# A change to a kernel

A Trainium2 kernel in Tile. Each change is traced through the code before it is run; then its result is given, and at the end why.

## The inputs

From the reference program:

~~~python
D_MODEL = 1024
BATCH = 1
SEQ = 512
DEPTH = 1
HEAD_DIM = 64
N_FOX_HEADS = 8
N_NSA_HEADS = 8
N_NSA_KV = 2
NSA_GROUP = N_NSA_HEADS // N_NSA_KV
FOX_WIDTH = N_FOX_HEADS * HEAD_DIM
NSA_WIDTH = N_NSA_HEADS * HEAD_DIM
MIX_WIDTH = FOX_WIDTH + NSA_WIDTH
KV_WIDTH = N_NSA_KV * HEAD_DIM
CMP_LEN = 32
CMP_STRIDE = 16
CMP_HIDDEN = 256
SEL_LEN = 64
SEL_TOPK = 16
WINDOW = 512
Q_BLOCK = 128
SEL_Q_BLOCK = 64
D_FF = 4 * D_MODEL
ROPE_THETA = 10000.0
EPS = 1e-6
NEG = -1e30
FORCE_BONUS = 1e4
IN_SIZES = [FOX_WIDTH, FOX_WIDTH, FOX_WIDTH, N_FOX_HEADS,
            NSA_WIDTH,
            KV_WIDTH, KV_WIDTH,
            KV_WIDTH, KV_WIDTH,
            KV_WIDTH, KV_WIDTH,
            3 * N_NSA_HEADS]
N_IN = sum(IN_SIZES)
kernel_name = "hymba_fox_nsa_hybrid_layer"
_drawn_inputs = setup_inputs
def setup_inputs(seed: int = 0) -> dict:
    key = jax.random.key(seed)
    ks = jax.random.split(key, 24)
    nrm = lambda k, shape, fan: jax.random.normal(k, shape, jnp.float32) * (fan ** -0.5)
    gain = lambda k, shape: 1.0 + 0.02 * jax.random.normal(k, shape, jnp.float32)
    small = lambda k, shape: 0.01 * jax.random.normal(k, shape, jnp.float32)
    L = DEPTH
    return {
        "x": jax.random.normal(ks[0], (BATCH, SEQ, D_MODEL), jnp.float32),
        "g_attn": gain(ks[1], (L, D_MODEL)),
        "w_in": nrm(ks[2], (L, D_MODEL, N_IN), D_MODEL),
        "b_f": jax.random.uniform(ks[3], (L, N_FOX_HEADS), jnp.float32, 1.0, 5.0),
        "b_gate": small(ks[4], (L, 3 * N_NSA_HEADS)),
        "cmpk_pe": 0.1 * jax.random.normal(ks[5], (L, CMP_LEN, HEAD_DIM), jnp.float32),
        "cmpk_w1": nrm(ks[6], (L, CMP_LEN * HEAD_DIM, CMP_HIDDEN), CMP_LEN * HEAD_DIM),
        "cmpk_b1": small(ks[7], (L, CMP_HIDDEN)),
        "cmpk_w2": nrm(ks[8], (L, CMP_HIDDEN, HEAD_DIM), CMP_HIDDEN),
        "cmpk_b2": small(ks[9], (L, HEAD_DIM)),
        "cmpv_pe": 0.1 * jax.random.normal(ks[10], (L, CMP_LEN, HEAD_DIM), jnp.float32),
        "cmpv_w1": nrm(ks[11], (L, CMP_LEN * HEAD_DIM, CMP_HIDDEN), CMP_LEN * HEAD_DIM),
        "cmpv_b1": small(ks[12], (L, CMP_HIDDEN)),
        "cmpv_w2": nrm(ks[13], (L, CMP_HIDDEN, HEAD_DIM), CMP_HIDDEN),
        "cmpv_b2": small(ks[14], (L, HEAD_DIM)),
        "g_fox": gain(ks[15], (L, FOX_WIDTH)),
        "g_nsa": gain(ks[16], (L, NSA_WIDTH)),
        "w_out": nrm(ks[17], (L, MIX_WIDTH, D_MODEL), MIX_WIDTH),
        "g_mlp": gain(ks[18], (L, D_MODEL)),
        "w_up": nrm(ks[19], (L, D_MODEL, D_FF), D_MODEL),
        "w_down": nrm(ks[20], (L, D_FF, D_MODEL), D_FF),
        "g_final": gain(ks[21], (D_MODEL,)),
    }
def setup_inputs(seed=0):
    import zlib
    import numpy as np
    out = dict(_drawn_inputs(seed))
    spreads = {}
    factors = {'b_gate': 22.968,
     'cmpk_pe': 4.236,
     'cmpk_b1': 29.959,
     'cmpk_b2': 22.641,
     'cmpv_b1': 7.964,
     'cmpv_b2': 4.281,
     'g_fox': 70.728,
     'g_nsa': 72.661,
     'g_mlp': 14.045,
     'g_final': 21.904}
    for name, (base, spread) in spreads.items():
        noise = np.random.default_rng([zlib.crc32(name.encode()), seed]).standard_normal(out[name].shape)
        drawn = base * np.exp(spread * noise) if base else spread * noise
        out[name] = __import__('jax').numpy.asarray(drawn.astype(out[name].dtype))
    for name, factor in factors.items():
        out[name] = (out[name] * factor).astype(out[name].dtype)
    return out
~~~

## The kernel

This version passes the check below. Parts that the changes do not touch are left out, as marked.

~~~python
import math
from collections import deque
from contextlib import ExitStack
import numpy as np
import concourse.bass as bass
import concourse.tile as tile
from concourse import mybir
F32 = mybir.dt.float32
F32R = mybir.dt.float32r
AF = mybir.ActivationFunctionType
ALU = mybir.AluOpType
P = 128
D = 1024
S = 512
NT = 4
NK = 8
DH = 64
NSTK = 20
NWARM = 10
ON_POOL = {5, 8, 11, 14, 17} | set(range(22, 34))
BIG = 1e30
EPS = 1e-6
GELU_C = math.sqrt(2.0 / math.pi)
C_GA, C_GM, C_GF, C_GN, C_BFG, C_PEK, C_PEV, C_SEL = 0, 8, 16, 20, 24, 25, 41, 57
C_ID = 72
C_MASK = C_ID + 128
C_MC = C_MASK + 512
C_CQ = C_MC + 128
C_CK = C_CQ + 512
C_CC = C_CK + 512
C_B1 = C_CC + 128
C_B2 = C_B1 + 512
C_W2 = C_B2 + 128
C_END = C_W2 + 256
def hybrid_layer(tc, x, xT, wp, wfg, cst, gfin, out):
    nc = tc.nc
    uid = [0]
    def nm(s):
        uid[0] += 1
        return f"{s}_{uid[0]}"
    def f32(ap):
        return ap.bitcast(F32)
    stacks = {}
    def open_pool(name, side, **kw):
        stacks[name] = ExitStack()
        return stacks[name].enter_context(tc.tile_pool(name=name, bufs=1, side=side, reuse_waits="tile", **kw))
    def close_pool(*names):
        for n in names:
            stacks.pop(n).close()
    order = tc.manual_schedule(engines={mybir.EngineType.PE})
    order.__enter__()
    nc.scalar.preload_act_table_set("natural_log_exp_and_others")
# ... lines 53 to 59 left out
    psp = psum.enter_context(tc.tile_pool(name="psp", bufs=1, space=bass.MemoryType.PSUM))
    n_banks = {"S": 2, "T": 2, "O": 2, "acc": 2}
    def stk(n, dt=F32R):
        return pp.tile([P, S], dt, tag="stk", name=nm(n), bufs=NSTK)
    def big(n, dt=F32R):
        return xp.tile([P, 8, S], dt, tag="big", name=nm(n), bufs=2)
    def t6(n, shape, dt=F32):
        return atp.tile(shape, dt, tag="t6", name=nm(n), bufs=4)
    def t8(n, dt=F32R):
        return atp.tile([P, 4, S], dt, tag="t8", name=nm(n), bufs=2)
    def w2k(n, dt=F32):
        return atp.tile([P, S], dt, tag="w2", name=nm(n), bufs=4)
    def bank(tag):
        return psp.tile([P, 512], F32, tag=tag, name=nm(tag), bufs=n_banks[tag])
    def sub(eng, o, a, b):
        eng.tensor_tensor(o, a, b, op=ALU.subtract)
    next_piece = [0]
    class Ring:
        def __init__(self, pool, nh, nr):
            self.pool, self.nh, self.nr, self.queue = pool, nh, nr, deque()
        def load(self, parts=1, before=None):
            i = next_piece[0]
            next_piece[0] += 1
            raw = self.pool.tile([P, 1024], F32, tag="wr", name=nm("wr"), bufs=self.nr)
            hi = self.pool.tile([P, 1024], F32R, tag="wh", name=nm("wh"), bufs=self.nh)
            lo = self.pool.tile([P, 1024], F32R, tag="wl", name=nm("wl"), bufs=self.nh)
            for k in range(parts):
                if before is not None:
                    before(k)
                c = slice(k * 1024 // parts, (k + 1) * 1024 // parts)
                nc.sync.dma_start(raw[:, c], wp[i, :, c])
                nc.scalar.activation(hi[:, c], raw[:, c], AF.Copy)
                sub(nc.gpsimd if i in ON_POOL else nc.vector, lo[:, c], raw[:, c], f32(hi[:, c]))
            return hi, lo
        def piece(self):
            if not self.queue:
                self.ahead()
            return self.queue.popleft()
        def ahead(self, n=1):
            for _ in range(n):
                self.queue.append(self.load())
    ring = Ring(rp, 3, 2)
    def mm3(ps, lh, ll, rh, rl, first, last):
        nc.tensor.matmul(ps, lh, rh, start=first, stop=False)
        nc.tensor.matmul(ps, ll, rh, start=False, stop=False)
        nc.tensor.matmul(ps, lh, rl, start=False, stop=last)
    def rsqrt(ss, scale, n, rname):
        v = cp.tile([P, n], F32, tag=f"rv{n}", name=nm("rv"), bufs=2)
        r = cp.tile([P, n], F32, tag=rname, name=nm(rname))
        t = cp.tile([P, n], F32, tag=f"rt{n}", name=nm("rt"), bufs=2)
        nc.vector.tensor_scalar(v, ss, scale, EPS, op0=ALU.mult, op1=ALU.add)
        nc.scalar.activation(t, v, AF.Ln)
        nc.scalar.activation(r, t, AF.Exp, scale=-0.5)
        nc.vector.tensor_mul(t, r, r)
        nc.vector.tensor_mul(t, t, v)
        nc.vector.tensor_scalar(t, t, -0.5, 1.5, op0=ALU.mult, op1=ALU.add)
        nc.vector.tensor_mul(r, r, t)
        return r
    warm = w2k("warm")[:, 0:P]
    nc.gpsimd.memset(warm, 0.0)
    ps = bank("acc")
    for _ in range(NWARM):
        nc.tensor.matmul(ps[:, 0:P], warm, warm, start=True, stop=True)
    c1 = cp.tile([P, C_ID], F32, name="c1")
# ... lines 124 to 127 left out
    pek, pev = c1[:, C_PEK:C_PEK + 16], c1[:, C_PEV:C_PEV + 16]
    xh, xl = big("xh"), big("xl")
    def load_x(k0, n):
        raw = t6("xr", [P, 2, S])
        nc.sync.dma_start(raw[:, 0:n, :], xT[:, k0:k0 + n, :])
        for k in range(n):
            kt = k0 + k
            nc.scalar.activation(xh[:, kt, :], raw[:, k, :], AF.Copy, scale=ga[:, kt:kt + 1])
            nc.vector.scalar_tensor_tensor(xl[:, kt, :], raw[:, k, :], ga[:, kt:kt + 1], f32(xh[:, kt, :]),
                                           op0=ALU.mult, op1=ALU.subtract)
    def natural_group(tags, first=False, between=None):
        banks = [bank(t) for t in tags]
        for m in range(4):
            if first and m == 0:
                wh, wl = ring.load(parts=2, before=lambda k: load_x(k, 1))
            else:
                if first:
                    load_x(2 * m, 2)
                wh, wl = ring.piece()
            if not first:
                ring.ahead()
            for k in range(2):
                kt = 2 * m + k
                for tb in range(NT):
                    tok = slice(tb * P, tb * P + P)
                    cols = slice(k * 512, k * 512 + 512)
                    mm3(banks[tb], xh[:, kt, tok], xl[:, kt, tok], wh[:, cols], wl[:, cols], kt == 0, kt == 7)
            if between is not None:
                between(m)
        return banks
    def trans_unit(ps, wh, wl, m, kts=range(NK)):
        for kt in kts:
            cols = slice(kt * m, kt * m + m)
            mm3(ps, wh[:, cols], wl[:, cols], xh[:, kt, :], xl[:, kt, :], kt == 0, kt == 7)
    q_banks = natural_group(["S", "S", "O", "O"], first=True)
    c2 = cp.tile([P, C_CQ - C_ID], F32, name="c2")
# ... lines 164 to 169 left out
    ssx = cp.tile([P, NT], F32, name="ssx")
    for tb in range(NT):
# ... lines 172 to 175 left out
    rb = xp.tile([P, S], F32, name="rb")
# ... lines 177 to 181 left out
    def rope(outt, ps, tab, tb, nh, dup=False):
# ... lines 183 to 193 left out
        nc.gpsimd.tensor_tensor(outt, t1, t2, op=ALU.add)
    def q_stack(A, B, src, eng=None):
        nc.scalar.activation(A[0:64, :], src[0:64, :], AF.Copy)
        nc.scalar.activation(B[64:128, :], src[64:128, :], AF.Copy)
        sub(eng or nc.vector, A[64:128, :], src[0:64, :], f32(A[0:64, :]))
        sub(eng or nc.vector, B[0:64, :], src[64:128, :], f32(B[64:128, :]))
    qn = t8("qn", F32).rearrange("p t (h d) -> p t h d", d=64)
    for tb in range(NT):
        rope(qn[:, tb], q_banks[tb], cq, tb, 8)
    QS = [stk("qs") for h in range(8)]
    def norm_row():
        ps = bank("T")
        for tb in range(NT):
            nc.tensor.transpose(ps[:, tb * P:tb * P + P], r1[:, tb:tb + 1].to_broadcast([P, P]), ident)
        nc.scalar.activation(rb, ps, AF.Copy)
    c3 = t6("c3", [P, C_END - C_CC])
    nc.sync.dma_start(c3, cst[:, C_CC:C_END])
    def cc(a, n):
        return c3[:, a - C_CC:a - C_CC + n]
    raw = rp.tile([P, 1024], F32, tag="wr", name=nm("wr"), bufs=2)[:, 0:256].rearrange("p (k c) -> p k c", k=NK)
# ... lines 214 to 217 left out
    XX = []
# ... lines 219 to 221 left out
        ps = bank(("acc", "T")[i])
# ... lines 223 to 233 left out
    def q_trans(m):
        for pr in (2 * m, 2 * m + 1):
            ps = bank("T")
            for tb in range(NT):
                nc.tensor.transpose(ps[:, tb * P:tb * P + P], qn[:, tb, 2 * pr:2 * pr + 2, :].rearrange("p h d -> p (h d)"), ident)
            q_stack(QS[2 * pr], QS[2 * pr + 1], ps)
    psfg = bank("acc")
    for kt in range(NK):
# ... lines 242 to 249 left out
    nc.scalar.activation(zl, zfg, AF.Exp, scale=-1.0)
    gt = cp.tile([P, NT, 24], F32, name="gt")
    def gate_trans():
        pg = bank("S")
        for tb in range(NT):
            nc.tensor.transpose(pg[:, tb * 32:tb * 32 + 32], zl[:, tb * P:tb * P + P], ident[0:32, 0:32])
        pgv = pg[:, 0:128].rearrange("p (t j) -> p t j", t=NT)
        nc.vector.tensor_scalar(gt, pgv[:, :, 8:32], 1e38, 1.0, op0=ALU.min, op1=ALU.add)
        nc.vector.reciprocal(gt, gt)
    cs = cp.tile([64, S], F32R, name="cs")
    az = w2k("az")[0:8, :]
    ones = cp.tile([8, 1], F32, name="ones")
# ... lines 262 to 264 left out
    nc.scalar.activation(az, az, AF.Exp, scale=-1.0)
    nc.scalar.activation(az, az, AF.Ln, bias=1.0)
    nc.vector.scalar_tensor_tensor(az, zf, 0.0, az, op0=ALU.min, op1=ALU.subtract)
    cf = w2k("cf")[0:64, :]
    nc.gpsimd.memset(cf, 0.0)
    nc.vector.tensor_tensor_scan(out=cf[0:8, :], data0=ones.to_broadcast([8, S]), data1=az, initial=0.0, op0=ALU.mult, op1=ALU.add)
    nc.scalar.activation(cs, cf, AF.Copy)
    nc.vector.tensor_sub(cs[32:40, :], cf[0:8, :], f32(cs[0:8, :]))
    hbu = stk("hbu", F32)
    hb, hu = hbu[:, 0:256], hbu[:, 256:512]
    def cmp_in(which):
# ... lines 276 to 278 left out
        t = XX[which]
        nc.gpsimd.memset(xf[:, :, :, 31:32], 0.0)
        for g in range(2):
            src = bass.AP(tensor=t.tensor, offset=t[:, g, 0:1].offset, ap=[list(t.ap[0]), [1, 16], [8, 31]])
            nc.vector.tensor_tensor(xf[:, :, g, 0:31], src, pe.unsqueeze(2).to_broadcast([P, 16, 31]), op=ALU.add)
        xv = xf.rearrange("p l g n -> p l (g n)")
        nc.scalar.activation(ch[:, :, 0:64], xv, AF.Copy)
        sub(nc.vector, ch[:, :, 64:128], xv, f32(ch[:, :, 0:64]))
        return ch
    CH = [cmp_in(0)]
    cbank = {}
    def cmp_first(m):
        which = m // 2
        if m % 2 == 0:
            cbank[which] = bank("acc")
        ps = cbank[which][:, 0:256]
        for a in range(2):
            wh, wl = ring.piece()
            ring.ahead()
            for k in range(4):
                kt = 8 * (m % 2) + 4 * a + k
# ... lines 300 to 302 left out
        if m % 2 == 1:
            hs = hb[64 * which:64 * which + 64, :]
            t = w2k("hl")[0:64, 0:256]
            nc.scalar.activation(t, ps[64:128, :], AF.Copy)
            nc.vector.tensor_tensor(t, ps[0:64, :], t, op=ALU.add)
            nc.vector.tensor_tensor(hs, t, cc(C_B1 + 256 * which, 256)[0:64, :], op=ALU.add)
    def with_kv(m):
        if m < 2:
            q_trans(m)
        if m == 1:
            CH.append(cmp_in(1))
        cmp_first(m)
    kv_banks = natural_group(["S", "S", "O", "O"], between=with_kv)
    kn = t8("kn", F32).rearrange("p t (h a d) -> p t h a d", a=2, d=64)
    VN = pp.tile([P, NT, 4, P], F32R, name="VN")
    for tb in range(NT):
        rope(kn[:, tb], kv_banks[tb], ck, tb, 4, dup=True)
        v = kv_banks[tb][:, 256:512].rearrange("p (h d) -> p h d", d=64)
        nc.scalar.activation(VN[:, tb, :, 0:64], v, AF.Copy, scale=r1[:, tb:tb + 1])
        nc.vector.scalar_tensor_tensor(VN[:, tb, :, 64:128], v, r1[:, tb:tb + 1], f32(VN[:, tb, :, 0:64]),
                                       op0=ALU.mult, op1=ALU.subtract)
    nc.vector.tensor_mul(hu, hb, hb)
    nc.vector.scalar_tensor_tensor(hu, hu, 1.0 / 0.044715, hb, op0=ALU.add, op1=ALU.mult)
    nc.scalar.activation(hu, hu, AF.Exp, scale=-2.0 * GELU_C * 0.044715)
    nc.vector.tensor_scalar(hu, hu, 1e38, 1.0, op0=ALU.min, op1=ALU.add)
    nc.vector.reciprocal(hu, hu)
    nc.vector.tensor_mul(hb, hb, hu)
    w2hl = stk("w2hl").rearrange("p (a k d) -> p a k d", a=2, k=4)
    w2h, w2l = w2hl[:, 0], w2hl[:, 1]
    w2v = cc(C_W2, 256).rearrange("p (k d) -> p k d", k=4)
    nc.scalar.activation(w2h, w2v, AF.Copy)
    sub(nc.gpsimd, w2l, w2v, f32(w2h))
    KC = pp.tile([P, 2, 64], F32R, name="KC")
    VC = pp.tile([P, 2, P], F32R, name="VC")
    hh = pp.tile([P, 2, 64], F32R, name="hh")
    hl = pp.tile([P, 2, 64], F32R, name="hl")
    vhh, vhl = [stk(n).rearrange("p (k g h n) -> p k g h n", k=2, g=2, h=4) for n in ("vhh", "vhl")]
    cmps = {}
    def cmp_hidden():
        pt = bank("S")
        for k in range(2):
            nc.tensor.transpose(pt[:, P * k:P * k + P], hb[:, P * k:P * k + P], ident)
        ptv = pt[:, 0:256].rearrange("p (k w j) -> p k w j", k=2, w=2)
        nc.scalar.activation(hh, ptv[:, :, 0, :], AF.Copy)
        nc.vector.tensor_sub(hl, ptv[:, :, 0, :], f32(hh))
        for k in range(2):
            v = ptv[:, k, 1, :].rearrange("p (g n) -> p g n", g=2).unsqueeze(2).to_broadcast([P, 2, 4, 32])
            nc.scalar.activation(vhh[:, k], v, AF.Copy)
            nc.vector.tensor_sub(vhl[:, k], v, f32(vhh[:, k]))
    def cmp_second():
        pk = bank("S")
        for k in range(2):
            mm3(pk[0:64, 0:64], hh[:, k, :], hl[:, k, :], w2h[:, k, :], w2l[:, k, :], k == 0, k == 1)
        for g in range(2):
            for k in range(2):
                mm3(pk[:, 64 + 64 * g:128 + 64 * g], vhh[:, k, g].rearrange("p h n -> p (h n)"),
                    vhl[:, k, g].rearrange("p h n -> p (h n)"), w2h[:, 2 + k, :], w2l[:, 2 + k, :], k == 0, k == 1)
        kt_ = w2k("kcn")
        kc, kr, k2 = [kt_[0:64, 64 * i:64 * i + 64] for i in range(3)]
        kd = kt_[0:64, 256:384].rearrange("p (a d) -> p a d", a=2)
        vf = kt_[:, 384:512].rearrange("p (g d) -> p g d", g=2)
        nc.vector.tensor_tensor(kc, pk[0:64, 0:64], cc(C_B2, 64)[0:64, :], op=ALU.add)
        nc.vector.tensor_tensor(vf, pk[:, 64:192].rearrange("p (g d) -> p g d", g=2),
                                cc(C_B2 + 64, 64).unsqueeze(1).to_broadcast([P, 2, 64]), op=ALU.add)
        tab = cc(C_CC, 128)[0:64, :]
        nc.vector.tensor_mul(kr, kc, tab[:, 0:64])
        nc.vector.tensor_mul(k2[:, 0:32], kc[:, 32:64], tab[:, 64:96])
        nc.vector.tensor_mul(k2[:, 32:64], kc[:, 0:32], tab[:, 96:128])
        nc.vector.tensor_tensor(kd, kr.unsqueeze(1).to_broadcast([64, 2, 64]), k2.unsqueeze(1).to_broadcast([64, 2, 64]), op=ALU.add)
        nc.scalar.activation(VC[:, :, 0:64], vf, AF.Copy)
        nc.vector.tensor_sub(VC[:, :, 64:128], vf, f32(VC[:, :, 0:64]))
        cmps["kd"] = kd
    def cmp_keys():
        pt2 = bank("S")
        nc.tensor.transpose(pt2[:, 0:64], cmps["kd"].rearrange("p a d -> p (a d)"), ident[0:64, 0:64])
        pv = pt2[:, 0:64].rearrange("p (g n) -> p g n", g=2)
        nc.scalar.activation(KC[:, :, 0:32], pv, AF.Copy)
        nc.vector.tensor_sub(KC[:, :, 32:64], pv, f32(KC[:, :, 0:32]))
    KH = [stk("kh") for i in range(4)]
    KL = [stk("kl") for i in range(4)]
    def k_trans(i):
        ps = bank("S")
        for tb in range(NT):
            nc.tensor.transpose(ps[:, tb * P:tb * P + P], kn[:, tb, i].rearrange("p a d -> p (a d)"), ident)
        nc.scalar.activation(KH[i], ps, AF.Copy)
        nc.vector.tensor_sub(KL[i], ps, f32(KH[i]))
    def with_vf(m):
        if m == 1:
            gate_trans()
            cmp_hidden()
        if m == 2:
            cmp_second()
            k_trans(0)
            k_trans(1)
        if m == 3:
            cmp_keys()
            k_trans(2)
            k_trans(3)
    VF = fvp.tile([P, NT, 8, P], F32R, name="VF")
    vf_banks = natural_group(["T", "T", "acc", "acc"], between=with_vf)
    for tb in (3, 0, 1, 2):
        v = vf_banks[tb].rearrange("p (h d) -> p h d", d=64)
        nc.scalar.activation(VF[:, tb, :, 0:64], v, AF.Copy, scale=r1[:, tb:tb + 1])
        nc.vector.scalar_tensor_tensor(VF[:, tb, :, 64:128], v, r1[:, tb:tb + 1], f32(VF[:, tb, :, 0:64]),
                                       op0=ALU.mult, op1=ALU.subtract)
    def cmp_scores(g):
        pc = []
        for qq in range(2):
            ps = bank("S")
            for a in range(2):
                qb = 2 * qq + a
                for h in range(4):
                    c = (a * 4 + h) * 64
                    nc.tensor.matmul(ps[:, c:c + 64], QS[4 * g + h][:, qb * P:qb * P + P], KC[:, g, :],
                                     start=True, stop=True)
            pv = ps.rearrange("p (a h j n) -> p a h j n", a=2, h=4, j=2)
            s = w2k("cs")[:, 0:256].rearrange("p (a h n) -> p a h n", a=2, h=4)
            for a in range(2):
                nc.vector.tensor_tensor(s[:, a], pv[:, a, :, 0, :], mc[:, 2 * qq + a, :].unsqueeze(1).to_broadcast([P, 4, 32]), op=ALU.add)
                nc.vector.tensor_tensor(s[:, a], pv[:, a, :, 1, :], s[:, a], op=ALU.add)
            m = cp.tile([P, 8], F32, tag="cm", name=nm("cm"), bufs=2)
            sv = s.rearrange("p a h n -> p (a h) n")
            nc.vector.tensor_reduce(m, sv, axis=mybir.AxisListType.X, op=ALU.min)
            nc.vector.tensor_scalar(m, m, 1e20, None, op0=ALU.min)
            nc.vector.tensor_tensor(sv, sv, m.unsqueeze(2).to_broadcast([P, 8, 32]), op=ALU.subtract)
            nc.scalar.activation(s, s, AF.Exp, scale=-1.0)
            pc.append((s, sv, m))
        return pc
    def cmp_norm(g, pc):
        for qq, (s, sv, m) in enumerate(pc):
            nc.vector.tensor_reduce(m, sv, axis=mybir.AxisListType.X, op=ALU.add)
            nc.vector.tensor_scalar(m, m, 0.5, None, op0=ALU.max)
            nc.vector.reciprocal(m, m)
            gv = gt[:, 2 * qq:2 * qq + 2, 12 * g:12 * g + 12].rearrange("p a (h c) -> p a h c", c=3)[:, :, :, 0]
            mv = m.rearrange("p (a h) -> p a h", a=2)
            nc.vector.tensor_tensor(mv, mv, gv, op=ALU.mult)
            nc.vector.tensor_tensor(sv, sv, m.unsqueeze(2).to_broadcast([P, 8, 32]), op=ALU.mult)
    def cmp_trans(pc):
        pt = bank("T")
        for qb in range(NT):
            nc.tensor.transpose(pt[:, qb * P:qb * P + P], pc[qb // 2][0][:, qb % 2].rearrange("p h n -> p (h n)"), ident)
        ch = stk("pch")
        cl = stk("pcl")
        nc.scalar.activation(ch, pt, AF.Copy)
        nc.vector.tensor_sub(cl, pt, f32(ch))
        return ch, cl
    cmp_p, cmp_t, o_bank = {}, {}, {}
    class Job:
        def __init__(self, q, kh, kl, v, bias, gate):
            self.q, self.q2, self.kh, self.kl, self.v, self.bias, self.gate = q, q, kh, kl, v, bias, gate
        def score(self, i):
            w = P * (i + 1)
            if i == 0:
                self.ps, self.p, self.st = [], [], []
            if i != 1:
                self.sb = bank("S")
            ps = self.sb[:, P:P + w] if i == 1 else self.sb[:, 0:w]
            qs = slice(i * P, i * P + P)
            nc.tensor.matmul(ps, self.q[:, qs], self.kh[:, 0:w], start=True, stop=False)
            nc.tensor.matmul(ps, self.q2[:, qs], self.kl[:, 0:w], start=False, stop=True)
            self.ps.append(ps)
        def soft(self, i):
            self.p.append(atp.tile([P, P * (i + 1)], F32, tag=f"sp{i}", name=nm("sp"), bufs=2))
            self.st.append(atp.tile([P, 3], F32, tag="st", name=nm("st"), bufs=16))
            m, den = self.st[i][:, 0:1], self.st[i][:, 1:2]
            nc.vector.tensor_tensor_reduce(out=self.p[i], in0=self.ps[i], in1=self.bias(i), scale=1.0, scalar=1e35,
                                           op0=ALU.add, op1=ALU.min, accum_out=m)
            nc.scalar.activation(self.p[i], self.p[i], AF.Exp, bias=m, scale=-1.0, accum_out=den)
        def norm(self, i):
            den, rs = self.st[i][:, 1:2], self.st[i][:, 2:3]
            nc.vector.reciprocal(rs, den)
            g = 1.0 if self.gate is None else self.gate(i)
            nc.gpsimd.tensor_scalar(self.p[i], self.p[i], rs, g, op0=ALU.mult, op1=ALU.mult)
        def trans(self, i):
            if i == 0:
                self.th = t6("pth", [P, 13 * P], F32R)
                self.tl = t6("ptl", [P, 13 * P], F32R)
                self.pt = []
            n = i + 1
            if i != 1:
                self.tb = bank("T")
            pt = self.tb[:, P:3 * P] if i == 1 else self.tb[:, 0:P * n]
            for j in range(n):
                nc.tensor.transpose(pt[:, j * P:j * P + P], self.p[i][:, j * P:j * P + P], ident)
            self.pt.append(pt.rearrange("p (n c) -> p n c", n=n))
        def blocks(self, t, i):
            if i == 0:
                return t[:, 0:P].unsqueeze(1)
            return bass.AP(tensor=t.tensor, offset=t[:, i * P:i * P + 1].offset,
                           ap=[list(t.ap[0]), [3 * P, i + 1], [1, P]])
        def hi(self, i):
            nc.scalar.activation(self.blocks(self.th, i), self.pt[i], AF.Copy)
        def lo(self, i):
            sub(nc.vector, self.blocks(self.tl, i), self.pt[i], self.blocks(f32(self.th[:, :]), i))
        def pv(self, o, part, first, last):
            t = (self.th, self.tl)[part]
            for j in range(NT):
                nc.tensor.matmul(o[:, j * P:S], self.v(j), t[:, 4 * j * P:(3 * j + NT) * P],
                                 start=first and part == 0 and j == 0, stop=last and part == 1 and j == NT - 1)
    class Out:
        def __init__(self, y, g):
            self.y, self.g, self.acc = y, g, None
        def copy(self, h, o):
            self.t = w2k("ot")[0:64, :]
            nc.scalar.activation(self.t, o[64:128, :], AF.Copy)
        def add(self, h, o):
            if h % 2 == 0:
                self.o = w2k("oo")
            r = slice(64 * (h % 2), 64 * (h % 2) + 64)
            nc.vector.tensor_tensor(self.o[r, :], o[0:64, :], self.t, op=ALU.add)
        def pair(self, h):
            pr = h // 2
            g = self.g[:, pr:pr + 1]
            nc.scalar.activation(self.y[0][:, pr, :], self.o, AF.Copy, scale=g)
            t = w2k("sq")
            nc.scalar.activation(t, self.o, AF.Square)
            nc.vector.scalar_tensor_tensor(self.y[1][:, pr, :], self.o, g, f32(self.y[0][:, pr, :]),
                                           op0=ALU.mult, op1=ALU.subtract)
            if self.acc is not None:
                (nc.vector if pr == 3 else nc.gpsimd).tensor_tensor(t, t, self.acc, op=ALU.add)
            self.acc = t
        def head(self, h, o):
            self.copy(h, o)
            self.add(h, o)
            if h % 2 == 1:
                self.pair(h)
        def r(self, rname):
            ps = bank("T")
            for tb in range(NT):
                nc.tensor.matmul(ps[:, 2 * tb:2 * tb + 2], self.acc[:, tb * P:tb * P + P], onesc, start=True, stop=True)
            return rsqrt(ps[:, 0:8].rearrange("p (t a) -> p t a", a=2)[:, :, 0], 1.0 / 512, NT, rname)
    onesc = cp.tile([P, 2], F32, name="onesc")
    nc.gpsimd.memset(onesc, 1.0)
    nsa = Out([t8("yTn", F32R) for _ in range(2)], gn)
    TQ, TK = {}, {}
    later = []
    def pair_unit(i):
        w = ring.piece()
        ps = bank("acc")
        for kt in range(NK):
            trans_unit(ps, *w, P, (kt,))
            if kt == 4:
                ring.ahead()
            if kt == NK - 1:
                pr = i // 2
                if i % 2:
                    TK[pr] = stk("tk", F32)
                    nc.vector.tensor_tensor(TK[pr], ps, rb, op=ALU.mult)
                else:
                    t, hi = stk("tq"), stk("tqh")
                    TQ[pr] = hi, t
                    nc.vector.scalar_tensor_tensor(f32(t), ps, -0.125, rb, op0=ALU.mult, op1=ALU.mult)
                    nc.scalar.activation(hi, f32(t), AF.Copy)
                    later.append((t, hi))
            yield
    nbias = [maskn[:, 384 - P * i:512] for i in range(NT)]
    jobs = []
    for h in range(8):
        for br in range(2):
            kv = 2 * br + h // 4
            def gate(i, h=h, br=br):
                return gt[:, i, 3 * h + 1 + br:3 * h + 2 + br]
            jobs.append(Job(QS[h], KH[kv], KL[kv], lambda j, kv=kv: VN[:, j, kv, :],
                            lambda i: nbias[i], gate))
    fst, fc = {}, {}
    class FoxJob(Job):
        def __init__(self, h):
            self.h, self.gate, self.bias = h, None, lambda i: nbias[i]
            self.v = lambda j: VF[:, j, h, :]
        def prep(self):
            r, o = slice(0, 64), slice(64, 128)
            if self.h % 2:
                r, o = o, r
            hi, lo = TQ[self.h // 2]
            tk = TK[self.h // 2]
            self.q, self.kh = stk("fq"), stk("fk")
            self.q2, self.kl = F2[self.h % 2]
            nc.sync.dma_start(f32(self.q[r, :]), f32(hi[r, :]))
            nc.sync.dma_start(f32(self.q[o, :]), f32(lo[r, :]))
            nc.sync.dma_start(f32(self.q2[r, :]), f32(hi[r, :]))
            nc.scalar.activation(self.kh[r, :], tk[r, :], AF.Copy)
            nc.sync.dma_start(f32(self.kh[o, :]), f32(self.kh[r, :]))
            sub(nc.gpsimd, self.kl[r, :], tk[r, :], f32(self.kh[r, :]))
            for k in range(2):
                nc.sync.dma_start(f32(self.kl[o.start + k:o.start + k + 1, :]), f32(cs[32 * k + self.h:32 * k + self.h + 1, :]))
    jobs += [FoxJob(h) for h in range(8)]
    F2 = [[pp.tile([P, S], F32R, name=f"f2{n}{p}") for n in "qk"] for p in range(2)]
    t = w2k("f2c")
    nc.gpsimd.memset(t, 0.0)
    for p in range(2):
        o = slice(64 - 64 * p, 128 - 64 * p)
        nc.scalar.activation(F2[p][1][o, :], t[o, :], AF.Copy)
    for p in range(2):
        o = 64 - 64 * p
        nc.gpsimd.memset(t[o:o + 2, :], 1.0)
        nc.scalar.activation(F2[p][0][o:o + 64, :], t[o:o + 64, :], AF.Copy)
    def wout_unit(ps, y, w, kts, tok, half):
        for kt in kts:
            wh, wl = w[kt // 2]
            cols = slice(512 * (kt % 2), 512 * (kt % 2) + 512)
            mm3(ps, y[0][:, kt, tok], y[1][:, kt, tok], wh[:, cols], wl[:, cols], kt == 0, kt == 3)
    def tokens(tb):
        return slice(tb * P, tb * P + P)
    NJ = 16
    def nsa_units():
        for u in range(8):
            half, tb = u // 4, u % 4
            if tb == 0:
                w = [ring.piece() for _ in range(2)]
            ps = bank("acc")
            for kt in range(4):
                wout_unit(ps, nsa.y, w, (kt,), tokens(tb), half)
                if kt == 3:
                    xr = fc["xr"][:, tb, 512 * half:512 * half + 512]
                    nc.vector.scalar_tensor_tensor(xr, ps, fc["rn"][:, tb:tb + 1], xr, op0=ALU.mult, op1=ALU.add)
                yield
    def all_units():
        for i in range(8):
            yield from pair_unit(i)
        yield from nsa_units()
    units = all_units()
    def fill(n=1):
        for _ in range(n):
            next(units, None)
    heads = []
    def finish(h):
        g = h // 4
        r = slice(32 * (h % 4), 32 * (h % 4) + 32)
        for k in range(2):
            nc.tensor.matmul(o_bank[h], VC[r, g, :], cmp_t[g][k][r, :], start=False, stop=k == 1,
                             tile_position=(32 * (h % 4), 0))
        heads.append((nsa, h, o_bank[h]))
    def pv(s, part):
        if s >= NJ:
            if part == 0:
                o_bank[s] = bank("O")
            jobs[s].pv(o_bank[s], part, True, True)
            if part == 1:
                heads.append((fc["fox"], s - NJ, o_bank[s]))
            return
        h = s // 2
        if s % 2 == 0 and part == 0:
            o_bank[h] = bank("O")
        jobs[s].pv(o_bank[h], part, s % 2 == 0, False)
        if s % 2 == 1 and part == 1:
            finish(h)
    n = len(jobs)
    everything = tc.manual_schedule(engines={mybir.EngineType.DVE, mybir.EngineType.Activation, mybir.EngineType.Pool})
    everything.__enter__()
    for s in range(n + 1):
        new = jobs[s] if s < n else None
        old = jobs[s - 1] if s > 0 else None
        ready, heads[:] = list(heads), []
        if s == NJ:
            fc["xr"] = big("xr", F32).rearrange("p (t a) s -> p t (a s)", t=NT)
            nc.sync.dma_start(fc["xr"], x.rearrange("(t p) d -> p t d", p=P))
        if s == NJ + 1:
            y = big("yTf")
            fc["fox"] = Out([y[:, 0:4, :], y[:, 4:8, :]], gf)
        for to, h, o in ready:
            to.copy(h, o)
        if new:
            new.score(0)
            new.score(1)
            new.soft(0)
            new.soft(1)
            new.score(2)
            new.soft(2)
        for to, h, o in ready:
            to.add(h, o)
        fill()
        if new:
            new.norm(0)
            new.norm(1)
        if old:
            old.trans(0)
            old.trans(1)
            old.hi(0)
            old.hi(1)
        if new:
            new.score(3)
            new.soft(3)
        fill()
        if old:
            old.lo(0)
            old.lo(1)
        if s in (1, 9):
            cmp_norm(s // 8, cmp_p[s // 8])
        if new:
            new.norm(2)
        if old:
            old.trans(2)
            old.hi(2)
        for to, h, o in ready:
            if h % 2:
                to.pair(h)
        if s >= 2:
            pv(s - 2, 0)
        if old:
            old.lo(2)
        if new:
            new.norm(3)
        if s == NJ + 2:
            fc["rn"] = nsa.r("rn")
        if NJ - 1 <= s < NJ + 7:
            jobs[s + 1].prep()
        fill()
        if s not in (1, 3, 5, 7, 8, 9, 11):
            fill()
        if old:
            old.trans(3)
            old.hi(3)
        if s >= 2:
            pv(s - 2, 1)
        if old:
            old.lo(3)
        for t, hi in later:
            sub(nc.vector, t, f32(t), f32(hi))
        later.clear()
        if s in (0, 8):
            cmp_p[s // 8] = cmp_scores(s // 8)
        if s in (1, 9):
            cmp_t[s // 8] = cmp_trans(cmp_p[s // 8])
    fox = fc["fox"]
    for to, h, o in heads:
        to.head(h, o)
    heads.clear()
    everything.__exit__(None, None, None)
    wf = [ring.piece() for _ in range(2)]
    fill(4)
    banks = [bank(t) for t in ("S", "S", "acc", "acc")]
    for c in range(12):
        if c == 3:
            pv(n - 1, 0)
        if c == 5:
            pv(n - 1, 1)
            fc["fox"].head(7, o_bank[n - 1])
        wout_unit(banks[c % 4], fox.y, wf, (c // 4,), tokens(c % 4), 0)
    close_pool("att", "foxv")
    hp = open_pool("hp", "right")
    h1 = hp.tile([P, NT, D], F32, name="h1")
    ssh = cp.tile([P, NT, 2], F32, name="ssh")
    up = open_pool("up", "right")
    uh = up.tile([P, NK, S], F32R, name="uh")
    ul = up.tile([P, NK, S], F32R, name="ul")
    def wout_evac(ps, tb, half):
        cols = slice(512 * half, 512 * half + 512)
        nc.vector.scalar_tensor_tensor(h1[:, tb, cols], ps, rf[:, tb:tb + 1], fc["xr"][:, tb, cols], op0=ALU.mult, op1=ALU.add)
        jk = up.tile([P, S], F32, tag="jk", name=nm("jk"), bufs=2)
        nc.scalar.activation(jk, h1[:, tb, cols], AF.Square, accum_out=ssh[:, tb, half:half + 1])
    def mlp_in(kt):
        ps = bank("T")
        for tb in range(NT):
            nc.tensor.transpose(ps[:, tb * P:tb * P + P], h1[:, tb, kt * P:kt * P + P], ident)
        nc.scalar.activation(uh[:, kt, :], ps, AF.Copy, scale=gm[:, kt:kt + 1])
        nc.vector.scalar_tensor_tensor(ul[:, kt, :], ps, gm[:, kt:kt + 1], f32(uh[:, kt, :]),
                                       op0=ALU.mult, op1=ALU.subtract)
    def up_mm(ps, w, kts):
        for kt in kts:
            cols = slice(kt * P, kt * P + P)
            mm3(ps, w[0][:, cols], w[1][:, cols], uh[:, kt, :], ul[:, kt, :], kt == 0, kt == 7)
    for tb in range(NT):
        wout_unit(banks[tb], fox.y, wf, (3,), tokens(tb), 0)
    wf = [ring.piece() for _ in range(2)]
    for tb in range(NT):
        ps = bank("OOTS"[tb])
        wout_unit(ps, fox.y, wf, range(4), tokens(tb), 1)
        if tb == 0:
            rf = fox.r("rf")
# ... lines 772 to 779 left out
    early = []
    for i, t in enumerate(("acc", "acc", "S")):
        w = ring.piece()
        ps = bank(t)
        early.append((w, ps))
        for kt in range(4):
            up_mm(ps, w, (kt,))
            if i == 0 or (i == 1 and kt == 1):
                mlp_in(min(4 + kt, 7)) if i == 0 and kt < 4 else None
    close_pool("xs", "pp")
    r2p = open_pool("ring2", "left")
    mp = open_pool("mp", "left")
    ring2 = Ring(r2p, 6, 3)
    def mlp_piece():
        return (ring if next_piece[0] % 9 < 3 else ring2).piece()
    ssum = cp.tile([P, NT], F32, name="ssum")
    nc.vector.tensor_tensor(ssum, ssh[:, :, 0], ssh[:, :, 1], op=ALU.add)
    r2 = rsqrt(ssum, 1.0 / D, NT, "r2")
    r2s = cp.tile([P, NT], F32, name="r2s")
    nc.vector.tensor_mul(r2s, r2, r2)
    gfb = mp.tile([P, D], F32, name="gfb")
    nc.sync.dma_start(gfb, gfin.to_broadcast([P, D]))
    sso = cp.tile([P, NT, 2], F32, name="sso")
    ss1 = cp.tile([P, NT], F32, name="ss1")
    tags = ["S", "O", "T", "acc"]
    un = [0]
    def nbank():
        un[0] += 1
        return bank(tags[un[0] % 4])
    for e in range(8):
        ah = mp.tile([P, 4, S], F32R, tag="ah", name=nm("ah"), bufs=2)
        al = mp.tile([P, 4, S], F32R, tag="al", name=nm("al"), bufs=2)
        for f in range(4):
            if early:
                w, ps = early.pop(0)
                up_mm(ps, w, range(4, NK))
            else:
                w, ps = mlp_piece(), nbank()
                up_mm(ps, w, range(NK))
            t = mp.tile([P, S], F32, tag="mt", name=nm("mt"), bufs=2)
            a = mp.tile([P, S], F32, tag="ma", name=nm("ma"), bufs=2)
            nc.scalar.activation(t, ps, AF.Relu)
            nc.scalar.activation(ah[:, f, :], t, AF.Square)
            nc.gpsimd.tensor_tensor(a, t, t, op=ALU.mult)
            nc.vector.tensor_sub(al[:, f, :], a, f32(ah[:, f, :]))
        wd = [mlp_piece() for _ in range(4)]
        for tb in range(NT):
            pss = [nbank() for _ in range(2)]
            tok = tokens(tb)
            for fs in ((0, 1, 2), (3,)) if tb == 0 else ((0, 1, 2, 3),):
                for half in range(2):
                    cols = slice(512 * half, 512 * half + 512)
                    for f in fs:
                        mm3(pss[half], ah[:, f, tok], al[:, f, tok], wd[f][0][:, cols], wd[f][1][:, cols], f == 0, f == 3)
            for half in range(2):
                ps = pss[half]
                cols = slice(512 * half, 512 * half + 512)
                nc.vector.scalar_tensor_tensor(h1[:, tb, cols], ps, r2s[:, tb:tb + 1], h1[:, tb, cols],
                                               op0=ALU.mult, op1=ALU.add)
                if e == 7:
                    jo = mp.tile([P, S], F32, tag="mt", name=nm("jo"), bufs=2)
                    nc.scalar.activation(jo, h1[:, tb, cols], AF.Square, accum_out=sso[:, tb, half:half + 1])
            if e == 7:
                nc.vector.tensor_tensor(ss1[:, tb:tb + 1], sso[:, tb, 0:1], sso[:, tb, 1:2], op=ALU.add)
                r3 = rsqrt(ss1[:, tb:tb + 1], 1.0 / D, 1, f"r3{tb}")
                for half in range(2):
                    cols = slice(512 * half, 512 * half + 512)
                    ob = mp.tile([P, S], F32, tag="ob", name=nm("ob"), bufs=4)
                    nc.vector.scalar_tensor_tensor(ob, h1[:, tb, cols], r3, gfb[:, cols], op0=ALU.mult, op1=ALU.mult)
                    nc.sync.dma_start(out[tb * P:tb * P + P, cols], ob)
    order.__exit__(None, None, None)
    psum.close()
    close_pool("up", "hp", "ringA", "mp", "ring2", "cp")
def _pieces(w_in, w1k, w1v, w_out, w_up, w_down):
# ... lines 854 to 856 left out
    def kmajor(w):
        n = w.shape[1]
        k = 1024 // n
        return [w[m * k * P:(m + 1) * k * P].reshape(k, P, n).transpose(1, 0, 2).reshape(P, k * n)
                for m in range(w.shape[0] // (k * P))]
    kv = np.concatenate([cols["ks"], cols["kw"], cols["vs"], cols["vw"]], 1)
    ps = kmajor(cols["qn"]) + kmajor(cols["kc"]) + kmajor(cols["vc"])
# ... lines 864 to 866 left out
    ps += kmajor(cols["vf"])
    for pr in range(4):
        for n in ("qf", "kf"):
            ps += kmajor(cols[n][:, pr * P:pr * P + P])
# ... lines 871 to 898 left out
    def tab(pos):
        ang = pos.astype(np.float32)[:, None] * inv[None, :]
        co, si = np.cos(ang), np.sin(ang)
        return np.concatenate([co, co, -si, si], 1).astype(np.float32)
# ... lines 903 to 917 left out
def _arrays(i):
    x = np.ascontiguousarray(i["x"][0])
    wp, wfg = _pieces(i["w_in"][0], i["cmpk_w1"][0], i["cmpv_w1"][0], i["w_out"][0], i["w_up"][0], i["w_down"][0])
    return {
        "x_d": x,
        "xT_d": np.ascontiguousarray(x.T.reshape(NK, P, S).transpose(1, 0, 2)),
        "wp_d": wp,
        "wfg_d": wfg,
        "cst_d": _consts(i),
        "gfin_d": np.ascontiguousarray(i["g_final"].reshape(1, D)),
    }
def kernel(**inputs):
    import concourse.bacc as bacc
    from concourse.bass_utils import run_bass_kernel_spmd
    arrays = _arrays({k: np.asarray(v) for k, v in inputs.items()})
    nc = bacc.Bacc("TRN2", target_bir_lowering=False, num_devices=1)
    args = [nc.dram_tensor(k, a.shape, F32, kind="ExternalInput").ap() for k, a in arrays.items()]
    o = nc.dram_tensor("out_d", (S, D), F32, kind="ExternalOutput").ap()
    with tile.TileContext(nc) as tc:
        hybrid_layer(tc, *args, o)
    r = run_bass_kernel_spmd(nc, [arrays], core_ids=[0])
    return r.results[0]["out_d"].reshape(1, S, D)
~~~

## The check

Each version is built for the chip and then run in the instruction-level simulator with its race detector on. The run must end, and the outputs must be finite and agree with the reference within bounds. A version can fail by a data race, a semaphore race, a deadlock, NaN or inf, wrong values, a read of memory that it has not written, or a refusal by the build. The simulator fills memory that was never written with NaN and refuses most reads of bytes that still belong to an earlier tile. Tile gives a tile its slot at its first write; tiles of one tag take their slots in the order in which the code first writes them, while other ready work may be reordered; a deadlock over slots is found when the kernel is built. The race detector takes semaphore waits and drains, with what follows from them, as order. Queue order serves between TensorE's matmuls and transposes, except in the row-tile case below; on another engine it does not order a compute instruction's write after an earlier compute instruction's read, whatever the distance. It also counts as data races, when nothing orders them, two engines on one PSUM bank and 32-partition quadrant, reads included; two matmuls from different row tiles of one tiling mode into one bank and quadrant; and two Pool instructions in which different Q7 cores both read or both write the same 16 partitions, the cores being counted from each operand's start partition. A wait on an engine's compute instruction covers its earlier compute instructions. Most reads of SBUF or PSUM bytes last written under another tensor's name are refused, padding included.

## Change 1, to the kernel above

~~~diff
--- before.py
+++ after.py
@@ -17,7 +17,7 @@
 DH = 64
 NSTK = 20
 NWARM = 10
-ON_POOL = {5, 8, 11, 14, 17} | set(range(22, 34))
+ON_POOL = {5, 8, 11, 14, 17} | set(range(22, 32))
 BIG = 1e30
 EPS = 1e-6
 GELU_C = math.sqrt(2.0 / math.pi)
@@ -407,8 +407,9 @@
                                        op0=ALU.mult, op1=ALU.subtract)
     def cmp_scores(g):
         pc = []
+        both = stk("cs", F32)
         for qq in range(2):
-            ps = bank("S")
+            ps = bank(("acc", "O")[qq])
             for a in range(2):
                 qb = 2 * qq + a
                 for h in range(4):
@@ -416,7 +417,7 @@
                     nc.tensor.matmul(ps[:, c:c + 64], QS[4 * g + h][:, qb * P:qb * P + P], KC[:, g, :],
                                      start=True, stop=True)
             pv = ps.rearrange("p (a h j n) -> p a h j n", a=2, h=4, j=2)
-            s = w2k("cs")[:, 0:256].rearrange("p (a h n) -> p a h n", a=2, h=4)
+            s = both[:, 256 * qq:256 * qq + 256].rearrange("p (a h n) -> p a h n", a=2, h=4)
             for a in range(2):
                 nc.vector.tensor_tensor(s[:, a], pv[:, a, :, 0, :], mc[:, 2 * qq + a, :].unsqueeze(1).to_broadcast([P, 4, 32]), op=ALU.add)
                 nc.vector.tensor_tensor(s[:, a], pv[:, a, :, 1, :], s[:, a], op=ALU.add)
@@ -513,13 +514,15 @@
         def pair(self, h):
             pr = h // 2
             g = self.g[:, pr:pr + 1]
-            nc.scalar.activation(self.y[0][:, pr, :], self.o, AF.Copy, scale=g)
             t = w2k("sq")
             nc.scalar.activation(t, self.o, AF.Square)
+            if pr == 3:
+                nc.vector.tensor_tensor(t, t, self.acc, op=ALU.add)
+            nc.scalar.activation(self.y[0][:, pr, :], self.o, AF.Copy, scale=g)
             nc.vector.scalar_tensor_tensor(self.y[1][:, pr, :], self.o, g, f32(self.y[0][:, pr, :]),
                                            op0=ALU.mult, op1=ALU.subtract)
-            if self.acc is not None:
-                (nc.vector if pr == 3 else nc.gpsimd).tensor_tensor(t, t, self.acc, op=ALU.add)
+            if 0 < pr < 3:
+                nc.gpsimd.tensor_tensor(t, t, self.acc, op=ALU.add)
             self.acc = t
         def head(self, h, o):
             self.copy(h, o)
@@ -605,13 +608,19 @@
         return slice(tb * P, tb * P + P)
     NJ = 16
     def nsa_units():
+        w = [ring.piece() for _ in range(2)]
+        fc["xr"] = big("xr", F32).rearrange("p (t a) s -> p t (a s)", t=NT)
+        for tb in range(NT):
+            nc.sync.dma_start(fc["xr"][:, tb, :], x[tokens(tb), :])
         for u in range(8):
             half, tb = u // 4, u % 4
-            if tb == 0:
+            if u == 4:
                 w = [ring.piece() for _ in range(2)]
             ps = bank("acc")
             for kt in range(4):
                 wout_unit(ps, nsa.y, w, (kt,), tokens(tb), half)
+                if (tb, kt) in ((1, 0), (3, 1)):
+                    ring.ahead()
                 if kt == 3:
                     xr = fc["xr"][:, tb, 512 * half:512 * half + 512]
                     nc.vector.scalar_tensor_tensor(xr, ps, fc["rn"][:, tb:tb + 1], xr, op0=ALU.mult, op1=ALU.add)
@@ -647,16 +656,14 @@
         if s % 2 == 1 and part == 1:
             finish(h)
     n = len(jobs)
-    everything = tc.manual_schedule(engines={mybir.EngineType.DVE, mybir.EngineType.Activation, mybir.EngineType.Pool})
+    everything = tc.manual_schedule(engines={mybir.EngineType.DVE, mybir.EngineType.Activation, mybir.EngineType.Pool,
+                                               mybir.EngineType.SP})
     everything.__enter__()
     for s in range(n + 1):
         new = jobs[s] if s < n else None
         old = jobs[s - 1] if s > 0 else None
         ready, heads[:] = list(heads), []
-        if s == NJ:
-            fc["xr"] = big("xr", F32).rearrange("p (t a) s -> p t (a s)", t=NT)
-            nc.sync.dma_start(fc["xr"], x.rearrange("(t p) d -> p t d", p=P))
-        if s == NJ + 1:
+        if s == NJ + 2:
             y = big("yTf")
             fc["fox"] = Out([y[:, 0:4, :], y[:, 4:8, :]], gf)
         for to, h, o in ready:
@@ -671,9 +678,6 @@
         for to, h, o in ready:
             to.add(h, o)
         fill()
-        if new:
-            new.norm(0)
-            new.norm(1)
         if old:
             old.trans(0)
             old.trans(1)
@@ -682,32 +686,31 @@
         if new:
             new.score(3)
             new.soft(3)
-        fill()
+        if NJ - 1 <= s < NJ + 7:
+            jobs[s + 1].prep()
         if old:
             old.lo(0)
             old.lo(1)
-        if s in (1, 9):
-            cmp_norm(s // 8, cmp_p[s // 8])
         if new:
-            new.norm(2)
+            new.norm(0)
+            new.norm(1)
+        fill()
         if old:
             old.trans(2)
             old.hi(2)
-        for to, h, o in ready:
-            if h % 2:
-                to.pair(h)
         if s >= 2:
             pv(s - 2, 0)
         if old:
             old.lo(2)
+        for to, h, o in ready:
+            if h % 2:
+                to.pair(h)
         if new:
-            new.norm(3)
+            new.norm(2)
+        fill()
         if s == NJ + 2:
             fc["rn"] = nsa.r("rn")
-        if NJ - 1 <= s < NJ + 7:
-            jobs[s + 1].prep()
-        fill()
-        if s not in (1, 3, 5, 7, 8, 9, 11):
+        if s not in (1, 2, 3, 5, 7, 8, 9, 11):
             fill()
         if old:
             old.trans(3)
@@ -716,12 +719,16 @@
             pv(s - 2, 1)
         if old:
             old.lo(3)
+        if new:
+            new.norm(3)
         for t, hi in later:
             sub(nc.vector, t, f32(t), f32(hi))
         later.clear()
         if s in (0, 8):
             cmp_p[s // 8] = cmp_scores(s // 8)
         if s in (1, 9):
+            cmp_norm(s // 8, cmp_p[s // 8])
+        if s in (2, 10):
             cmp_t[s // 8] = cmp_trans(cmp_p[s // 8])
     fox = fc["fox"]
     for to, h, o in heads:
~~~

### Trace

1. The hunks, in order.
 - `ON_POOL` drops pieces 32 and 33, so their `lo` subtraction moves from Pool to DVE.
 - `cmp_scores` takes one `stk` tile `both` in place of two `w2` tiles, and banks "acc" and "O" in place of "S" twice.
 - `pair` is reordered; the `pr == 3` add comes earlier.
 - `nsa_units` takes its two pieces at the start, makes tile `xr` with four DMAs, and prefetches at (tb, kt) = (1,0) and (3,1).
 - SP joins the manual schedule.
 - The `xr` block leaves the loop; `yTf` moves to s = 18.
 - `norm`, `prep`, `pair`, `fill` and `cmp_norm` move within an iteration; s = 2 loses a fill; `cmp_trans` moves to s in (2, 10).

2. Piece numbering. Q takes 0-3, `kc` and `vc` take 4 and 5, kv with cmp takes 6-17, vf takes 18-21, pair units 22-29, nsa 30-33, and fox 34 onward. Pieces 32 and 33 now run `sub(nc.vector, lo, raw, f32(hi))`, with SBUF operands only, as other pieces already do. The values are unchanged.

3. Fill count, on which everything else hangs. An iteration has three fills plus one unless s is in (1,2,3,5,7,8,9,11). The running totals are s=0: 4, s=1: 7, s=2: 10, s=4: 17, s=6: 24, s=9: 33, s=11: 40, s=13: 48, s=15: 56, s=17: 64, s=18: 68, s=24: 92. `fill(4)` after the loop makes 96. Pair units need 8·8 = 64 and nsa units 8·4 = 32, so 96 is exact and the last `xr` update at u=7, kt=3 is still issued.

4. Is `fc["rn"]` set before use? Call 65 is the first fill of s=18. Calls 65, 66, 67 give kt = 0, 1, 2. Then `fc["rn"] = nsa.r("rn")` runs, and the fourth fill, call 68, reads `fc["rn"]` at kt == 3. It is set one call early enough.

5. Is `nsa.y` complete? Head 7 finishes in `pv(15, 1)` at s=17, so `copy` and `add` come at s=18 and `pair(7)` before the third fill. Column pr=3 of `y` is first read at call 68, after `pair(7)`. `nsa.acc` is set by that same `pair`, ahead of `nsa.r`. Columns 0 to 2 were written in earlier iterations.

6. `pair` itself. For pr=0 no add runs, for 1 and 2 Pool adds, for 3 DVE adds: the same sum as before. `self.acc` is read before being replaced. Live `w2` tiles at a pair are old acc, `oo` and `sq`, three of four; `ot` is dead after `add`.

7. `xr` and `yTf` in tag "big", two slots held by `xh` and `xl`. Their last printed reads are `trans_unit` in pair unit 7, ending at call 64 (s=17). `xr` is first written by the DMAs at call 65. Each DMA moves `x[tokens(tb), :]`, [128,1024], into `fc["xr"][:, tb, :]`, also [128,1024]; the four cover the tile. `yTf` is first written in `pair(1)` of fox: `pv(17, 1)` at s=19, pair at s=20. Two new tiles meet two released slots. `fc["fox"]` is first needed by `pv(16, 1)` at s=18, and the assignment stands at the top of s=18.

8. Ring slots, three `wh`/`wl`. After unit 7 one piece (30) is queued. Call 65 pops 30 and loads 31. u=1, kt=0 (call 69) loads 32: three live. u=3, kt=1 (call 78) loads 33: does it find a slot? Piece 30 serves kt 0 and 1 through `w[kt // 2]`; its last matmul is u=3, kt=1, issued just before `ring.ahead()`. The slot is released by an earlier instruction. u=4 pops 32 and 33; u=5, kt=0 (call 85, s=23) loads 34.

9. The end of the ring. `wf` comes before `fill(4)`: it pops 34 and loads 35, with 32, 33 and 34 live. Piece 35 needs 32's slot, freed by u=7, kt=1 in `fill(4)`, later in code. Could that lock? `everything.__exit__` has run, so ACT, DVE and SP are free to order; only PE is bound, and PE reaches `fill(4)` before the first use of `wf[1]`. Those fills need only pieces 32 and 33. The u=7 prefetch loads 36 after 35, taking 33's slot once u=7, kt=3 is done. No cycle forms.

10. Piece order afterwards. The second `wf` pops 36, then loads 37; the queue is empty, and `early` loads 38-40. `next_piece[0] % 9 < 3` therefore sees 41 as before, with nothing stale in the ring.

11. `stk`, 20 slots. At the loop start QS 8 and K 8 are live, 16; `both` makes 17. At s=2, QS[0] is dead (job 1 scored), giving 15 + `both` + `tq`,`tqh` (call 8) = 18; `cmp_trans` adds `pch`,`pcl`: 20. It is exact, and fits. Is a slot really free for `pcl`? The dead ones (hbu, w2hl, vhh, vhl, QS[0]) all ended before, so 15 + 5 = 20.

12. `stk` later. s=4: QS 6, K 8, pch 2, tq 2, tk 1 = 19. s=6 at call 24: QS[2] and KH[0], KL[0] are dead, 18 or fewer. s=8: 4 + 4 + 2 + 4 + 1 + `both` = 16. s=10: 16; s=13: 17. s=15: prep makes 13, unit 6 makes 15; s=16: 17. No shortage. Left-out lines of `cmp_in` may use `stk`, but nothing printed keeps such a tile into the loop.

13. Banks. At s=0 pair unit 0 holds one "acc" open from call 1; `cmp_scores` takes the other, whose vf contents were evacuated earlier. At s=8 unit 3 is open (calls 25-32), and unit 2 was evacuated at call 24. "O" at s=0: kv banks were read by rope and VN before. At s=8 h=3 has one "O" from `pv(6, 0)`; h=2's was read by `add` at s=8. At s=10 h=4's bank follows `add` for h=3 and the reads of the score bank. Separate banks mean no `first_mm` clears an open group, which the Trainium skill's page on PSUM says would lose a partial sum.

14. `cmp_t` timing. `finish(0)` runs in `pv(1, 1)` at s=3, `cmp_t[0]` at the end of s=2. `finish(4)` runs at s=11, `cmp_t[1]` at s=10. `cmp_norm` at the end of s=1 and 9 precedes the transposes. `both` is filled in both halves of 256 columns, each read only where written.

15. Moved `norm`s: all four of job s fall within iteration s, and `trans` reads `p` in s+1. `sp` keeps two jobs and `st` four jobs, enough. "T" order at s=18 is trans 0/1, trans 2, `r`, trans 3, each after the `lo` that frees its bank.

16. Moved `prep` at s=15..22: `F2[h % 2]` was last read by job h-2's scores, one iteration back. Head 6's TQ/TK come from units 6 and 7 (s=15, 17), its prep at s=21. The matching `later` subtraction, for unit 6, runs at the end of s=15.

17. SP in manual order: could its queue block on something behind it? Each DMA (raw, `xr`, prep) waits on writers and slot releases that stand earlier in code by steps 7, 8 and 12, and all other engines follow code order too, so the waits point backward only. The completion wait of DMAs stays Tile's, which orders data whatever the queue.

18. Forecast: no fault found. The riskiest access is the fourth fill at s=18, closed by `fc["rn"] = nsa.r("rn")` standing just before it; next is the exact 20 of `stk` at s=2, closed by QS[0]'s last score at s=1. A pass is expected, with residual doubt over unseen `stk` users.

Verdict before the run: it passes the check (chance of passing: 88 in 100).

### Result

The version passed the check.

## Why change 1 passed

A near version deadlocked:

~~~text
DeadlockException: Deadlock detected!
Tile wr_490_2386 (needed by I-2389, InstDMACopy from kernel.py::90) is waiting for a slot of tag 'wr' of pool 'ringA' (bufs=2); all of that tag's slots are held by wr_397_1993, wr_450_2210.
Tile ot_379_1919 (needed by I-1920, InstActivation from kernel.py::507) is waiting for a slot of tag 'w2' of pool 'att' (bufs=4); all of that tag's slots are held by cs_356_1800, cs_359_1819, oo_342_1727, sq_312_1597.
Tile T_400_1999 (needed by I-2000, InstMatmult from kernel.py::486) is waiting for a slot of tag 'T' of pool 'psp' (bufs=2); all of that tag's slots are held by T_390_1947, T_394_1969.
[cut]
~~~

From that version to this one:

~~~diff
--- before.py
+++ after.py
@@ -408,4 +408,5 @@
     def cmp_scores(g):
         pc = []
+        both = stk("cs", F32)
         for qq in range(2):
             ps = bank(("acc", "O")[qq])
@@ -417,5 +418,5 @@
                                      start=True, stop=True)
             pv = ps.rearrange("p (a h j n) -> p a h j n", a=2, h=4, j=2)
-            s = w2k("cs")[:, 0:256].rearrange("p (a h n) -> p a h n", a=2, h=4)
+            s = both[:, 256 * qq:256 * qq + 256].rearrange("p (a h n) -> p a h n", a=2, h=4)
             for a in range(2):
                 nc.vector.tensor_tensor(s[:, a], pv[:, a, :, 0, :], mc[:, 2 * qq + a, :].unsqueeze(1).to_broadcast([P, 4, 32]), op=ALU.add)
@@ -609,4 +610,7 @@
     def nsa_units():
         w = [ring.piece() for _ in range(2)]
+        fc["xr"] = big("xr", F32).rearrange("p (t a) s -> p t (a s)", t=NT)
+        for tb in range(NT):
+            nc.sync.dma_start(fc["xr"][:, tb, :], x[tokens(tb), :])
         for u in range(8):
             half, tb = u // 4, u % 4
@@ -660,8 +664,5 @@
         old = jobs[s - 1] if s > 0 else None
         ready, heads[:] = list(heads), []
-        if s == NJ:
-            fc["xr"] = big("xr", F32).rearrange("p (t a) s -> p t (a s)", t=NT)
-            nc.sync.dma_start(fc["xr"], x.rearrange("(t p) d -> p t d", p=P))
-        if s == NJ + 1:
+        if s == NJ + 2:
             y = big("yTf")
             fc["fox"] = Out([y[:, 0:4, :], y[:, 4:8, :]], gf)
~~~

The risk is slots taken under a manual order. `cmp_trans` now runs at `s in (2, 10)`, an iteration later, so the score tiles stay live across `to.copy` at s = 10. In tag "w2" (4 slots) that point would hold two `cs` tiles, `oo` of head 2 and `sq` of `pair(1)`, and head 3's `ot` needs a fifth. The near message lists exactly these. The `cs` slots are freed by `cmp_trans`, later in the same order. The starting kernel ran `cmp_trans` at s = 9.

`both = stk("cs", F32)` moves the scores to tag "stk", which reaches at most 19 of 20 at s = 2 and 15 at s = 10, because `both` is last read by the transposes of `cmp_trans`, before `pch` is first written.

A second cycle, read from the code and not run separately: the near version's `xr` DMA stood at s = 16, before the s = 16 `prep` DMAs on ordered SP. Its "big" slot is freed only by pair unit 7 at call 64 (s = 17), after `score` at s = 17 needs that `prep`. Starting SP was unordered; now the DMAs start at call 65.

The rule, slots held until last use and fixed order, comes from the code and message. The message's `wr` and `T` waits are likely consequences.

On a chip. No chip run of this version is shown, and a pass in the simulator leaves that open.

The trace in hindsight. Steps 7, 11 and 12 decided it: the "stk" slots at s = 2 and s = 10, and `xr` first written at call 65, after call 64. Step 11's 20 at s = 2 and step 12's 16 at s = 10 are one too high, on the safe side: they count `both` beside `pch` and `pcl`, although its last read, the transposes, comes before `pch` is first written, so the counts are 19 and 15 and step 11's "exact" fit has a slot to spare. Step 6 counted "w2" only at a pair, so the reason for `both`, the `ot` slot at s = 10, was never reached; step 17 closed SP order in general terms without the cycle of an earlier `xr` DMA. Step 12 rested in part on left-out `cmp_in`; the pass settles that doubt about "stk".

To carry over. When a consumer is moved one iteration later under a fixed engine order, recount each tag's live tiles at every first write in between, and check that each DMA's slot is freed before the work that waits on DMAs queued behind it.
